# Bidirectional SSD plus attention block, then windowed grouped-query attention, 512 tokens

A Trainium2 kernel in Tile, and a series of changes to it. Each change is traced through the code, then its result is given.

The kernel runs a block in which a bidirectional state-space scan (`ssd`, two groups of four heads) and windowed attention (`project`, `attend`, four head pairs) feed one output projection, followed by feed-forward layers and a second, grouped-query attention block. PE does the matmuls and transposes into eight one-bank PSUM tags handed out in rings (`PA`, `PT`, `PS`, `PO`); V and the activation engine drain them, GP takes SBUF-only products, and the sync queue loads weights and biases. Precision is kept by splitting operands into an F32R part and its remainder and adding two or three products. SBUF tiles come from small slot rings such as SN (nine), ST (three) and SP (two); a slot passes on once every access of its earlier tile is done, and semaphores are generated from the tile accesses. The residual stream lives in four `x[tb]` tiles, which `residual` updates and `store` writes to `out`.

## The inputs

The reference program's inputs, by name, type and shape:

~~~text
x: float32 [1, 512, 1024]
c: float32 [1, 1024]
ctx: float32 [1, 256, 1024]
c_ctx: float32 [1024]
ada_w: float32 [1, 1024, 6144]
ada_b: float32 [1, 6144]
norm1_w: float32 [1, 1024]
w_in: float32 [1, 1024, 3088]
rpb: float32 [1, 8, 15, 31]
ssd_conv_w: float32 [1, 3, 1024]
ssd_conv_b: float32 [1, 1024]
dt_bias: float32 [1, 2, 8]
a_log: float32 [1, 2, 8]
ssd_d: float32 [1, 8]
ssd_norm_w: float32 [1, 512]
w_out: float32 [1, 1024, 1024]
norm2_w: float32 [1, 1024]
ffn_w_up: float32 [1, 1024, 5632]
ffn_conv_w: float32 [1, 3, 2816]
ffn_conv_b: float32 [1, 2816]
ffn_w_down: float32 [1, 2816, 1024]
final_norm_w: float32 [1024]
c_2: float32 [1, 1024]
rel_bias_2: float32 [32, 16]
att_w_qkv_2: float32 [1, 1024, 1536]
att_w_o_2: float32 [1, 1024, 1024]
att_sink_2: float32 [1, 16]
ret_w_in_2: float32 [0, 1024, 6144]
ret_w_o_2: float32 [0, 2048, 1024]
ret_decay_fwd_2: float32 [0, 4]
ret_decay_bwd_2: float32 [0, 4]
ada_w_2: float32 [1, 1024, 6144]
ada_b_2: float32 [1, 6144]
mix_norm_pre_2: float32 [1, 1024]
mix_norm_post_2: float32 [1, 1024]
ffn_norm_pre_2: float32 [1, 1024]
ffn_norm_post_2: float32 [1, 1024]
ffn_w_in_2: float32 [1, 1024, 5632]
ffn_w_out_2: float32 [1, 2816, 1024]
~~~

## The kernel

This version passes the check below. Parts that the changes do not touch are left out, as marked.

~~~python
import os
from contextlib import ExitStack
import itertools
import numpy as np
import concourse.bass as bass
from concourse import mybir
from concourse._compat import with_exitstack
from concourse.masks import make_identity
F32 = mybir.dt.float32
F32R = mybir.dt.float32r
AF = mybir.ActivationFunctionType
ALU = mybir.AluOpType
PSUM = bass.MemoryType.PSUM
D = 1024
S = 512
LC = 256
NF = 22
NEG = -1e30
HEAD_SCALE = 0.125
COL_C, COL_CC, COL_C2 = 0, 8, 16
COL_N1, COL_N2, COL_MP, COL_FP = 24, 32, 40, 48
COL_B = 56
COL_B2 = 88
COL_CW, COL_CB = 120, 144
COL_FW, COL_FB = 152, 218
N_COLS = 256
ROW_G1, ROW_G2, ROW_G1_2, ROW_G2_2, ROW_MPOST, ROW_FPOST, ROW_FINAL, ROW_MISC = range(8)
BK0 = (0, 8, 24, 32)
BTYPE = (0, 1, 1, 2)
@with_exitstack
def tile_hybrid_then_windowed_gqa(ctx, tc, A, out, dbg=None):
    nc = tc.nc
    cp = ctx.enter_context(tc.tile_pool(name="cp", bufs=1))
    wp = ctx.enter_context(tc.tile_pool(name="wp", bufs=2))
    hp_ = ctx.enter_context(tc.tile_pool(name="hp", bufs=1))
    ctr = [0]
    def nm(base):
        ctr[0] += 1
        return f"{base}{ctr[0]}"
    def slots(pool, tag, bufs):
        def f(dt=F32, n=512):
            return pool.tile([128, n], dt, tag=tag, name=nm(tag), bufs=bufs)
        return f
    def H():
        return [hp_.tile([128, 8, S], F32R, tag=t, name=nm(t)) for t in ("hh", "hl")]
    SM, SS = slots(cp, "sm", 24), slots(cp, "ss", 3)
    ADA = slots(wp, "ada", 2)
    WH, WL = slots(wp, "wh", 4), slots(wp, "wl", 4)
    pp_ = ctx.enter_context(tc.tile_pool(name="ps", bufs=1, space=PSUM, reuse_waits="tile"))
    banks = [slots(pp_, f"bank{i}", 1) for i in range(8)]
    pst = {}
    def psum(**roles):
        for r, ids in roles.items():
            ring = itertools.cycle(ids)
            pst[r] = lambda ring=ring: banks[next(ring)]()
    PA = lambda: pst["pa"]()
    PT = lambda: pst["pt"]()
    PS = lambda: pst["s"]()
    PO = lambda: pst["po"]()
    psum(pa=(0, 1, 2, 3), pt=(4, 5), po=(6, 7))
    def CT(n, dt=F32, base="c"):
        k = nm(base)
        return cp.tile([128, n], dt, tag=k, name=k)
# ... lines 64 to 66 left out
    V = nc.vector
    GP = nc.gpsimd
    def mm3(o, lh, ll, rh, rl, start, stop):
        mm(o, lh, rh, start=start, stop=False)
        mm(o, lh, rl, start=False, stop=False)
        mm(o, ll, rh, start=False, stop=stop)
    jobs = []
    XB = [(2048, 256), (2560, 128), (2816, 128)]
# ... lines 75 to 97 left out
    def fetch(i):
        src, k0, nk, pieces = plan[i]
        raw = wp.tile([128, 1024], F32, tag="wr", name=nm("wr"), bufs=3)
        c0, n = pieces[0]
        if n == D:
            home = A[src][128 * k0:128 * k0 + 128, :]
        elif n == 128:
            home = A[src + "_tiles"][c0 // 128]
        else:
            home = A[f"{src}_{c0}"][k0 // nk]
        nc.sync.dma_start(out=raw, in_=home)
        raws.append(raw)
    def load_w(src, k0, nk, pieces, room=None):
        i = taken[0]
        assert plan[i] == (src, k0, nk, pieces), (plan[i], src, k0, nk, pieces)
# ... lines 113 to 130 left out
    a1 = mix.enter_context(tc.tile_pool(name="a1", bufs=1))
    first = ExitStack()
    p1 = first.enter_context(tc.tile_pool(name="p1", bufs=1, side="right"))
    SA, HC, SB, SN, ST = slots(a1, "a", 8), slots(a1, "hc", 8), slots(p1, "b", 13), slots(p1, "n", 9), slots(p1, "t", 3)
    SR, KL = slots(p1, "r", 3), slots(p1, "kl", 2)
    SC, SP, SEL = slots(p1, "sc", 2), slots(p1, "sp", 2), slots(p1, "sel", 2)
# ... lines 137 to 146 left out
    def ada1(j):
        def load(t, a):
            nc.sync.dma_start(out=t, in_=A["ada1"][j, :, a:a + t.shape[1]])
            return t
        a, b, c = load(ADA(n=1024), 0), load(SN(), 1024), load(SN(), 1536)
        return [a[:, 256 * k:256 * k + 256] for k in range(4)] + [t[:, 256 * k:256 * k + 256] for t in (b, c) for k in range(2)]
# ... lines 153 to 168 left out
    V.tensor_scalar(cb1, col[:, COL_B + 8:COL_B + 16], 1.0, None, op0=ALU.add)
    def rstd_of(ss, n):
        ms = SM(n=2)
        V.tensor_scalar(ms[:, 0:1], ss, 1.0 / n, 1e-6, op0=ALU.mult, op1=ALU.add)
        GP.tensor_tensor(ms[:, 1:2], ms[:, 0:1], mhalf, op=ALU.pow)
        return ms[:, 1:2]
    def stats(halves, junk):
        ss = SM(n=4)
        for a in range(2):
            act(junk(), halves[a], AF.Square, accum_out=ss[:, a:a + 1])
        V.tensor_add(ss[:, 2:3], ss[:, 0:1], ss[:, 1:2])
        return rstd_of(ss[:, 2:3], D)
    def gemv(src, c0, ci):
        acc = wp.tile([128, 1024], F32, tag="acc", name=nm("acc"), bufs=1)
        for k in range(8):
            raw = ADA(n=1024)
            nc.sync.dma_start(out=raw, in_=src[128 * k:128 * k + 128, c0:c0 + D])
            if k == 0:
                V.tensor_scalar(acc, raw, csil[:, ci + k:ci + k + 1], None, op0=ALU.mult)
            else:
                V.scalar_tensor_tensor(acc, raw, csil[:, ci + k:ci + k + 1], acc, op0=ALU.mult, op1=ALU.add)
            yield
        return acc
    def halved(acc):
        hi, lo = WH(F32R, 1024), WL(F32R, 1024)
        act(hi, acc, AF.Copy)
        V.tensor_sub(lo, acc, hi)
        return hi, lo
    def sum_rows(p, parts, a):
        for t in parts:
            mm(p, onesr, t[:, a:a + 512], start=t is parts[0], stop=t is parts[1])
    def gemv_cols(acc, bank):
        parts, cols, junk = halved(acc), SS(n=20), ADA(n=1024)
        for a in range(0, D, 512):
            p = bank()
            sum_rows(p, parts, a)
            for f in range(4):
                o = 128 * f
                V.tensor_tensor_reduce(junk[:, a + o:a + o + 128], p[:, o:o + 128], ident, 1.0, 0.0, ALU.mult, ALU.add,
                                       cols[:, a // 128 + f:a // 128 + f + 1])
        return cols[:, 0:8]
    def brow(r, c0=0, n=D):
        return A["rows"][r:r + 1, c0:c0 + n].broadcast_to([128, n])
    def mod_job(o, src, c_sh, c_sc, ci, b_sh, b_sc, w, bank):
        acc = yield from gemv(src, c_sh, ci)
        V.tensor_add(o[:, 0:8], gemv_cols(acc, bank), col[:, b_sh:b_sh + 8])
        acc = yield from gemv(src, c_sc, ci)
        V.scalar_tensor_tensor(o[:, 8:16], gemv_cols(acc, bank), 1.0, col[:, b_sc:b_sc + 8], op0=ALU.add, op1=ALU.add)
        V.tensor_mul(o[:, 8:16], o[:, 8:16], col[:, w:w + 8])
    def gate_job(g, src, c0, ci, rb, rw, bank):
        acc = yield from gemv(src, c0, ci)
        b = ADA(n=1024)
# ... lines 221 to 230 left out
    def step_jobs():
        while jobs:
            try:
                next(jobs[0])
                return
            except StopIteration:
                jobs.pop(0)
    def finish_jobs():
        while jobs:
            step_jobs()
    cs32 = SEL(n=256).rearrange("p (k m) -> p k m", k=8)
    V.memset(cs32, 0.0)
    V.tensor_copy(cs32[:, :, 0:2], csil[:, 0:16].rearrange("p (v k) -> p k v", v=2))
    def normed(rows):
        n, ss = len(rows), SS(n=20)
        for i, t in enumerate(rows):
            act(SR(), t[0], AF.Square, accum_out=ss[:, i:i + 1])
            V.tensor_tensor_reduce(SR(), t[1], t[1], 1.0, 0.0, ALU.mult, ALU.add, ss[:, n + i:n + i + 1])
        r = ss[:, 2 * n:3 * n]
        V.tensor_add(r, ss[:, 0:n], ss[:, n:2 * n])
        V.tensor_scalar(r, r, 1.0 / D, 1e-6, op0=ALU.mult, op1=ALU.add)
        GP.tensor_tensor(ss[:, 3 * n:4 * n], r, mhalf.to_broadcast([128, n]), op=ALU.pow)
        for a in range(2):
            for i, t in enumerate(rows):
                V.tensor_scalar(t[a], t[a], ss[:, 3 * n + i:3 * n + i + 1], None, op0=ALU.mult)
# ... lines 256 to 259 left out
    def gemv2(j):
        pm = PO()
        for k in range(8):
            g = slice(32 * (k % 4), 32 * (k % 4) + 32)
            mm(pm[g, 0:256], cs32[:, k, :], adas[j][k], start=k < 4, stop=k >= 4)
        return pm
    def columns(j, pm):
        row, sums = ST(), SM(n=4)
        V.tensor_copy(row[:, 0:256], pm[:, 0:256])
        for q in range(2):
            tr(pm[:, 256 + 128 * q:384 + 128 * q], row[:, 128 * q:128 * q + 128], ident)
        V.tensor_reduce(sums.rearrange("p (q v) -> p q v", q=2),
                        pm[:, 256:512].rearrange("p (q g v) -> p q v g", q=2, g=4)[:, :, 0:2, :],
                        axis=mybir.AxisListType.X, op=ALU.add)
        V.tensor_scalar(m1[:, 0, j, :], sums[:, 0:2], cb1[:, j:j + 1], col[:, COL_N1 + j:COL_N1 + j + 1],
                        op0=ALU.add, op1=ALU.mult)
        V.tensor_scalar(m1[:, 1, j, :], sums[:, 2:4], col[:, COL_B + j:COL_B + j + 1], None, op0=ALU.add)
    def features(rows, j, v, hi, lo, n):
        px, full = PT(), ST()
        for tb, r in enumerate(rows):
            tr(px[:, 128 * tb:128 * tb + 128], r[j // 4][:, 128 * (j % 4):128 * (j % 4) + 128], ident)
        sb = dict(scale=m1[:, 0, j, v:v + 1], bias=m1[:, 1, j, v:v + 1])
        act(full[:, :n], px[:, :n], AF.Identity, **sb)
        V.tensor_copy(hi, full[:, :n])
        V.tensor_sub(lo, full[:, :n], hi)
    def ctx_features(j):
        t = HC(F32R)
        features(cx, j, 1, t[:, 0:256], t[:, 256:512], LC)
        hch.append(t[:, 0:256])
        hcl.append(t[:, 256:512])
# ... lines 290 to 317 left out
    def conv_silu(p, n, ft, dst):
        w = [col[:, COL_CW + 8 * t + ft:COL_CW + 8 * t + ft + 1] for t in range(3)]
        act(dst, p[:, :n], AF.Identity, scale=w[1], bias=col[:, COL_CB + ft:COL_CB + ft + 1])
        V.scalar_tensor_tensor(dst[:, 1:n], p[:, 0:n - 1], w[0], dst[:, 1:n], op0=ALU.mult, op1=ALU.add)
        V.scalar_tensor_tensor(dst[:, 0:n - 1], p[:, 1:n], w[2], dst[:, 0:n - 1], op0=ALU.mult, op1=ALU.add)
        act(dst, dst, AF.Silu)
    def wide_tile(W, c0, hh, hl, n=S, w=None):
        wh, wl = w or load_w(W, 0, 8, [(c0, 128)])
        p = PA()
        for k in range(8):
            mm3(p[:, :n], wh[:, k, :], wl[:, k, :], hh[k][:, :n], hl[k][:, :n], k == 0, k == 7)
        return p, (wh, wl)
# ... lines 330 to 337 left out
    tri, cosT, sinT = (a1.tile([128, 512], F32, tag=t, name=t) for t in ("tri", "cosT", "sinT"))
# ... lines 339 to 345 left out
    g1, mod2 = a1.tile([128, D], F32, tag="g1", name="g1"), CT(16, base="mod")
# ... lines 347 to 372 left out
    V.tensor_scalar(ea, misc[:, 16:32], -1.0, None, op0=ALU.mult)
    act(dts[:, 288:400], dts[:, 288:400], AF.Exp, scale=-1.0)
    V.tensor_scalar(s_, u, 2.0, None, op0=ALU.add)
    V.reciprocal(s_, s_)
    V.tensor_mul(s_, s_, u)
    V.tensor_mul(u, s_, s_)
    V.tensor_scalar(q, u, 1.0 / 19, None, op0=ALU.mult)
    for d in (17, 15, 13, 11, 9, 7, 5, 3):
        V.scalar_tensor_tensor(q, q, 1.0 / d, u, op0=ALU.add, op1=ALU.mult)
    V.scalar_tensor_tensor(q, q, 1.0, s_, op0=ALU.add, op1=ALU.mult)
    V.tensor_scalar(raw, raw, 0.0, None, op0=ALU.max)
    dt = CT(96, base="dtv")
    V.scalar_tensor_tensor(dt, q, 2.0, raw, op0=ALU.mult, op1=ALU.add)
    dA = CT(96, base="dA")
    V.scalar_tensor_tensor(dA.rearrange("p (c d) -> p c d", c=6), dt.rearrange("p (c d) -> p c d", c=6), -1.0,
                           ea[:, None, :].to_broadcast([128, 6, 16]), op0=ALU.mult, op1=ALU.mult)
    dA4 = dA.rearrange("p (c d h) -> p c d h", c=6, d=2)
    dt4 = dt.rearrange("p (c d h) -> p c d h", c=6, d=2)
# ... lines 391 to 394 left out
    for ft in xbc_order:
        w = load_w("w_in", 0, 8, [(2048 + 128 * ft, 128)])
        if ft not in xbc:
            p, _ = wide_tile(None, 0, hTh, hTl, w=w)
            xbc[ft] = SB()
            conv_silu(p, S, ft, xbc[ft])
        if ft < 6:
            p, _ = wide_tile(None, 0, hch, hcl, LC, w=w)
            if len(xbcc) % 2 == 0:
                tcx = SN()
            dst = tcx[:, 256 * (len(xbcc) % 2):256 * (len(xbcc) % 2) + 256]
            conv_silu(p, LC, ft, dst)
            xbcc[ft] = dst
    if dbg:
        dbg("xbc7", xbc[7])
    pe = PT()
    mm(pe[:, 0:32].rearrange("p (c h) -> p c h", c=4), Tf, dA4[:, 0:4, 0, :], start=True, stop=True)
    mm(pe[:, 32:64].rearrange("p (c h) -> p c h", c=4), Tb, dA4[:, 0:4, 1, :], start=True, stop=True)
    for a, U, d, c_far, c_near in ((64, Uf, 0, 5, 4), (112, Ub, 1, 4, 5)):
        mm(pe[:, a:a + 32].rearrange("p (c h) -> p c h", c=4), U, dA4[:, 0:4, d, :], start=True, stop=True)
        mm(pe[:, a + 8 * c_far:a + 8 * c_far + 8], U, dA4[:, c_far, d, :], start=True, stop=True)
        mm(pe[:, a + 8 * c_near:a + 8 * c_near + 8], U, dA4[:, c_near, d, :], start=True, stop=False)
        mm(pe[:, a + 8 * c_near:a + 8 * c_near + 8], ones, dA4[:, c_far, d, :], start=False, stop=True)
    mm(pe[:, 160:224], ones, dA[:, 0:64], start=True, stop=True)
    ex = CT(224, base="ex")
    act(ex, pe[:, :224], AF.Exp)
    cum = ex[:, 0:64].rearrange("p (d c h) -> p d c h", d=2, c=4)
    tot = ex[:, 160:224].rearrange("p (c d h) -> p c d h", c=4, d=2)
    wend = CT(96, base="wend")
    wv = wend.rearrange("p (d c h) -> p d c h", d=2, c=6)
    for d in range(2):
        V.tensor_mul(wv[:, d], ex[:, 64 + 48 * d:112 + 48 * d].rearrange("p (c h) -> p c h", c=6), dt4[:, :, d, :])
    both = ST()
    for g in range(2):
        src = pe[:, 0:64].rearrange("p (a h) -> p a h", h=8)[:, :, 4 * g:4 * g + 4]
        for i in range(4):
            V.tensor_scalar(both[:, 128 * g + 32 * i:128 * g + 32 * i + 32].rearrange("p (a e) -> p a e", e=4), src,
                            1.0 if i < 2 else -1.0, None, op0=ALU.mult)
    p = PT()
    for g in range(2):
        tr(p[:, 128 * g:128 * g + 128], both[:, 128 * g:128 * g + 128], ident)
    left, right, t = CT(256, F32R, base="lf"), [SA(F32R), SA(F32R)], ST()
    four = lambda t, r: t[r, :].rearrange("p (e i) -> p e i", e=4)
    top, second, low, last = slice(0, 64), slice(32, 64), slice(64, 128), slice(96, 128)
    mask = lambda r: grp[r, 0:4, None].to_broadcast([r.stop - r.start, 4, 128])
    for g in range(2):
        gs = slice(128 * g, 128 * g + 128)
        wide_cum = lambda r: p[r, None, gs].to_broadcast([r.stop - r.start, 4, 128])
        act(left[top, gs], ones[top, :], AF.Copy)
        V.tensor_copy(left[low, gs], p[low, gs])
        V.tensor_sub(left[last, gs], p[last, gs], left[last, gs])
        V.tensor_tensor(four(right[g], top), wide_cum(top), mask(top), op=ALU.mult)
        V.tensor_tensor(four(t, second), wide_cum(second), four(right[g], second), op=ALU.subtract)
        V.tensor_tensor(four(right[g], second), four(t, second), mask(second), op=ALU.mult)
        act(four(right[g], low), mask(low), AF.Copy)
    hd = lambda t, h: t.rearrange("p (h d) -> p h d", h=h)
    xc, bc = [], SN()
    for c in range(2):
        cs = slice(128 * c, 128 * c + 128)
        p = PT()
        for f in range(4):
            tr(p[:, 128 * f:128 * f + 128], xbcc[f][:, cs], ident)
        t = SN()
        act(t, p, AF.Copy)
        xc.append(t)
    p = PT()
    for c in range(2):
        for f in range(2):
            o = 256 * c + 128 * f
            tr(p[:, o:o + 128], xbcc[4 + f][:, 128 * c:128 * c + 128], ident)
    V.tensor_copy(bc, p)
    h0 = []
    for d in range(2):
        ws = []
        for c in range(2):
            t = ST()
            V.tensor_tensor(hd(t, 8), hd(xc[c], 8), wv[:, d, 4 + c, :, None].to_broadcast([128, 8, 64]), op=ALU.mult)
            ws.append(t)
        p = PT()
        for g in range(2):
            for c in range(2):
                mm(p[:, 256 * g:256 * g + 256], bc[:, 256 * c + 128 * g:256 * c + 128 * g + 128],
                   ws[c][:, 256 * g:256 * g + 256], start=c == 0, stop=c == 1)
        h = SN()
        act(h, p, AF.Copy)
        h0.append(h)
# ... lines 481 to 484 left out
    def ssd(g):
        gh = slice(4 * g, 4 * g + 4)
        xn = []
        for c2 in range(2):
            p = PT()
            for i in range(2):
                for f in range(2):
                    c = 2 * c2 + i
                    tr(p[:, 256 * i + 128 * f:256 * i + 128 * f + 128],
                       xbc[2 * g + f][:, 128 * c:128 * c + 128], ident)
            t = SN()
            act(t, p, AF.Copy)
            xn += [t[:, 0:256], t[:, 256:512]]
        p = PT()
        for c in range(4):
            tr(p[:, 128 * c:128 * c + 128], xbc[4 + g][:, 128 * c:128 * c + 128], ident)
        bn = SN()
        V.tensor_copy(bn, p)
        hin = [[None] * 4 for _ in range(2)]
        for d in range(2):
            hin[d][3 * d] = h0[d][:, 256 * g:256 * g + 256]
        for i in range(3):
            w, p, h2 = ST(), PT(), SN()
            for d in range(2):
                c = (i, 3 - i)[d]
                cs = slice(256 * d, 256 * d + 256)
                V.tensor_tensor(hd(w[:, cs], 4), hd(xn[c], 4), wv[:, d, c, gh, None].to_broadcast([128, 4, 64]),
                                 op=ALU.mult)
                mm(p[:, cs], bn[:, 128 * c:128 * c + 128], w[:, cs], start=True, stop=True)
                V.tensor_tensor(hd(h2[:, cs], 4), hd(hin[d][c], 4), tot[:, c, d, gh, None].to_broadcast([128, 4, 64]),
                                op=ALU.mult)
                hin[d][(i + 1, 2 - i)[d]] = h2[:, cs]
            V.tensor_add(h2, p, h2)
        for c in range(4):
            tk = slice(128 * c, 128 * c + 128)
            seg = []
            for d in range(2):
                sel, p = SEL(F32R, 128), PS()
                act(sel, left[:, 128 * g:128 * g + 128], AF.Copy, scale=grp[:, 4 + 4 * d + c:5 + 4 * d + c])
                mm(p, sel, right[g], start=True, stop=True)
                seg.append(p)
            E = SC()
            act(E, seg[0], AF.Relu, scale=-1.0)
            V.scalar_tensor_tensor(E, seg[1], 0.0, E, op0=ALU.min, op1=ALU.subtract)
            act(E, E, AF.Exp)
            w1, w2_ = SP(), SP()
            for t, T, d in ((w1, Tf, 0), (w2_, Tb, 1)):
                GP.tensor_tensor(hd(t, 4), T[:, None, :].to_broadcast([128, 4, 128]),
                                 dt4[:, c, d, gh, None].to_broadcast([128, 4, 128]), op=ALU.mult)
            GP.tensor_tensor(w1, w1, w2_, op=ALU.add)
            p = PT()
            mm(p[:, :128], xbc[4 + g][:, tk], xbc[6 + g][:, tk], start=True, stop=True)
            V.tensor_tensor(hd(E, 4), hd(E, 4), p[:, None, :128].to_broadcast([128, 4, 128]), op=ALU.mult)
            V.tensor_mul(E, E, w1)
            if g == 0:
                ys.append(SA())
            y = ys[c][:, 256 * g:256 * g + 256]
            GP.tensor_tensor(hd(y, 4), hd(xn[c], 4),
                             misc[:, 32 + 4 * g:36 + 4 * g, None].to_broadcast([128, 4, 64]), op=ALU.mult)
            if c % 2 == 0:
                ydd = PO()
            yd = ydd[:, 256 * (c % 2):256 * (c % 2) + 256]
            for h in range(4):
                mm(yd[:, 64 * h:64 * h + 64], E[:, 128 * h:128 * h + 128], xn[c][:, 64 * h:64 * h + 64],
                   start=True, stop=True)
            V.tensor_add(y, yd, y)
            p = PS()
            for d in range(2):
                mm(p[:, 256 * d:256 * d + 256], xbc[6 + g][:, tk], hin[d][c], start=True, stop=True)
            t = ST()
            V.tensor_tensor(t.rearrange("p (d h e) -> p d h e", d=2, h=4), p.rearrange("p (d h e) -> p d h e", d=2, h=4),
                            cum[:, :, c, gh, None].to_broadcast([128, 2, 4, 64]), op=ALU.mult)
            V.tensor_add(y, y, t[:, 0:256])
            V.tensor_add(y, y, t[:, 256:512])
    yTh, yTl = [], []
    def ssd_out():
        nwrow = SR()
        nc.sync.dma_start(out=nwrow, in_=brow(ROW_MISC, 0, 512))
        ws = [load_w("w_in", 2 * kc, 2, [(1536, 512)]) for kc in range(4)]
        ps = []
        for tb in range(4):
            t = slice(128 * tb, 128 * tb + 128)
            ps.append(PA())
            for k in range(8):
                wh, wl = ws[k // 2]
                mm3(ps[tb], hTh[k][:, t], hTl[k][:, t], wh[:, k % 2, :], wl[:, k % 2, :], k == 0, k == 7)
        for c in range(4):
            y, z = ys[c], SN()
            act(z, ps[c], AF.Silu)
            V.tensor_mul(y, y, z)
            ss = SM(n=2)
            act(z, y, AF.Square, accum_out=ss[:, 0:1])
            r = rstd_of(ss[:, 0:1], 512)
            V.scalar_tensor_tensor(y, y, r, nwrow, op0=ALU.mult, op1=ALU.mult)
            if dbg:
                dbg(f"y{c}", y)
            p = PT()
            for f in range(4):
                tr(p[:, 128 * f:128 * f + 128], y[:, 128 * f:128 * f + 128], ident)
            hi, lo = [(HC, SA)[c // 2](F32R) for _ in range(2)]
            act(hi, p, AF.Copy)
            V.tensor_sub(lo, p, hi)
            yTh.append(hi)
            yTl.append(lo)
    cr = lambda t: t.rearrange("p (r c) -> p c r", r=8)
    rc = lambda t: t.rearrange("p (c r) -> p c r", r=8)
    def rope(p):
        sw, t = SR(), SR()
        for b in range(4):
            o = 32 * (b ^ 1)
            act(rc(sw[32 * b:32 * b + 32, :]), cr(p[o:o + 32, :]), AF.Copy)
        V.tensor_tensor(rc(t), cr(p), rc(cosT), op=ALU.mult)
        V.tensor_mul(sw, sw, sinT)
        GP.tensor_tensor(t, t, sw, op=ALU.add)
        return t
    def values(p):
        t = SN(F32R)
        v, src = t.rearrange("p (j s d) -> p j s d", j=4, s=2), p.rearrange("p (j d) -> p j d", j=4)
        act(v[:, :, 0, :], src, AF.Copy)
        V.tensor_sub(v[:, :, 1, :], src, v[:, :, 0, :])
        return [t[:, 0:256], t[:, 256:512]]
    atT = []
    def project(hp):
        kp, w = wide_tile("w_in", 512 + 128 * hp, hTh, hTl)
        kcp, _ = wide_tile(None, 0, hch, hcl, LC, w=w)
        k = rope(kp)
        kk, kl = [SB(F32R), SB(F32R)], [SB(F32R), SB(F32R)]
        kc, kcl = SB(F32R), KL(F32R)
        for i in range(2):
            own, other = slice(64 * i, 64 * i + 64), slice(64 - 64 * i, 128 - 64 * i)
            ci = slice(256 * i, 256 * i + 256)
            for o in (own, other):
                act(kk[i][o, :], k[own, :], AF.Copy)
                act(kc[o, ci], kcp[own, :LC], AF.Copy)
            V.tensor_sub(kl[i][own, :], k[own, :], kk[i][own, :])
            V.tensor_sub(kcl[own, ci], kcp[own, :LC], kc[own, ci])
            act(kl[i][other, :], kl[i][own, :], AF.Copy)
            act(kcl[other, ci], kcl[own, ci], AF.Copy)
        qp, _ = wide_tile("w_in", 128 * hp, hTh, hTl)
        q = rope(qp)
        q2 = [SB(F32R), SB(F32R)]
        for i in range(2):
            own, other = slice(64 * i, 64 * i + 64), slice(64 - 64 * i, 128 - 64 * i)
            act(q2[i][own, :], q[own, :], AF.Copy, scale=HEAD_SCALE)
            V.scalar_tensor_tensor(q2[i][other, :], q[own, :], HEAD_SCALE, q2[i][own, :].bitcast(F32),
                                   op0=ALU.mult, op1=ALU.subtract)
        vp, w = wide_tile("w_in", 1024 + 128 * hp, hTh, hTl)
        vcp, _ = wide_tile(None, 0, hch, hcl, LC, w=w)
        vT, vcT = SR(), SR()
        act(rc(vT), cr(vp), AF.Copy)
        V.tensor_copy(vcT[:, :LC], vcp[:, :LC])
        return q2, kk, kl, kc, kcl, vT, vcT
    def attend(hp, ops):
        q2, kk, kl, kc, kcl, vT, vcT = ops
        vw = []
        for b2 in range(2):
            p = PA()
            for i in range(4):
                a = 8 * BK0[2 * b2 + i // 2] + 128 * (i % 2)
                tr(p[:, 128 * i:128 * i + 128], vT[:, a:a + 128], ident)
            for c in range(2):
                vw.append(values(p[:, 256 * c:256 * c + 256]))
        p = PA()
        for i in range(2):
            tr(p[:, 128 * i:128 * i + 128], vcT[:, 128 * i:128 * i + 128], ident)
        vc = values(p[:, :256])
        an, b2 = a1.tile([128, 512], F32, tag="tri", name=nm("an")), SN()
        nc.sync.dma_start(out=b2.rearrange("p (h k) -> p h k", h=2),
                          in_=A["bias1"][2 * hp:2 * hp + 2, 2].rearrange("h p k -> p h k"))
        for i in range(2):
            h = 2 * hp + i
            b1 = SN()
            nc.sync.dma_start(out=b1.rearrange("p (t k) -> p t k", t=2),
                              in_=A["bias1"][h, 0:2].rearrange("t p k -> p t k"))
            bias = (b1[:, 0:256], b1[:, 256:512], b2[:, 256 * i:256 * i + 256])
            po, st = PO(), SS(n=20)
            for b in range(4):
                s = PS()
                qa = q2[i][:, 128 * b:128 * b + 128]
                w, ci = slice(8 * BK0[b], 8 * BK0[b] + 256), slice(256 * i, 256 * i + 256)
                for o, hi, lo in ((slice(0, 256), kk[i][:, w], kl[i][:, w]), (slice(256, 512), kc[:, ci], kcl[:, ci])):
                    mm(s[:, o], qa, hi, start=True, stop=False)
                    mm(s[:, o], qa, lo, start=False, stop=True)
                sc = SC()
                V.tensor_tensor_reduce(sc[:, 0:256], s[:, 0:256], bias[BTYPE[b]], -1.0, 3e38, ALU.add, ALU.min,
                                       st[:, b:b + 1])
                V.tensor_tensor_reduce(sc[:, 256:512], s[:, 256:512], zeros.to_broadcast([128, 256]), -1.0,
                                       st[:, b:b + 1], ALU.add, ALU.min, st[:, 4 + b:5 + b])
                act(sc, sc, AF.Exp, scale=-1.0, bias=st[:, 4 + b:5 + b], accum_out=st[:, 8 + b:9 + b])
                pt = PT()
                for j in range(4):
                    tr(pt[:, 128 * j:128 * j + 128], sc[:, 128 * j:128 * j + 128], ident)
                hi, lo = SP(F32R), ST(F32R)
                act(hi, pt, AF.Copy)
                V.tensor_sub(lo, pt, hi)
                o = po[:, 128 * b:128 * b + 128]
                for j in range(4):
                    v = (vw[b][j] if j < 2 else vc[j - 2])[:, 128 * i:128 * i + 128]
                    c = slice(128 * j, 128 * j + 128)
                    mm(o, hi[:, c], v, start=j == 0, stop=False, skip_group_check=True)
                    mm(o[:, 0:64], lo[:, c], v[:, 0:64], start=False, stop=j == 3, skip_group_check=True)
            parts, a = po.rearrange("p (b s d) -> p b s d", b=4, s=2), an.rearrange("p (b e d) -> p b e d", b=4, e=2)[:, :, i, :]
            act(a, parts[:, :, 1, :], AF.Copy)
            V.tensor_tensor(a, parts[:, :, 0, :], a, op=ALU.add)
            V.reciprocal(st[:, 12:16], st[:, 8:12])
            V.tensor_tensor(a, a, st[:, 12:16, None].to_broadcast([128, 4, 64]), op=ALU.mult)
        if dbg:
            dbg(f"an{hp}", an)
        p = PT()
        for b in range(4):
            tr(p[:, 128 * b:128 * b + 128], an[:, 128 * b:128 * b + 128], ident)
        hi, lo = [(SA, HC)[hp // 2](F32R) for _ in range(2)]
        act(cr(hi), rc(p), AF.Copy)
        V.tensor_tensor(cr(lo), rc(p), cr(hi), op=ALU.subtract)
        atT.append((hi, lo))
    ssd(0)
    ops = project(0)
    ssd(1)
    for hp in range(4):
        attend(hp, ops)
        if hp < 3:
            ops = project(hp + 1)
    ssd_out()
    finish_jobs()
    first.close()
    xp = ctx.enter_context(tc.tile_pool(name="xp", bufs=1, side="right", reuse_waits="tile"))
    x = []
    for tb in range(4):
        t = xp.tile([128, D], F32, tag=f"x{tb}", name=f"x{tb}")
        nc.sync.dma_start(out=t, in_=A["x"][128 * tb:128 * tb + 128, :])
        x.append(t)
    two, third = ADA, slots(xp, "ada3", 1)
    ada_ring = itertools.cycle((two, two, third))
    ADA = lambda dt=F32, n=512: next(ada_ring)(dt, n)
    XT, GATE, XN, TM = slots(xp, "xt", 3), slots(xp, "gate", 2), slots(xp, "xn", 6), slots(xp, "tm", 2)
    junk_ = xp.tile([128, 512], F32, tag="jk", name="jk")
    JK = lambda: junk_
    psum(pa=(0, 6, 4, 5), pt=(1, 2, 3, 7))
    late = []
    def tick(n):
        for item in late:
            item[0] -= n
        while late and late[0][0] <= 0:
            late.pop(0)[1]()
    def nat_out(src, lhs, evac, ks, after=None, room=None, roomy=2):
        early = len(ks) - max(4, roomy)
        ps = [[PT(), PT()], [PT(), PT()], [PA(), PA()], [PA(), PA()]]
        def step(tb, k, w, start, stop, cols=(0, 1)):
            lh, ll = lhs(tb, k)
            for l, r in ((lh, w[0]), (lh, w[1]), (ll, w[0])):
                for a in cols:
                    mm(ps[tb][a], l, r[a], start=start and l is lh and r is w[0],
                       stop=stop and l is ll)
        def row_w(k, room=None):
            w = load_w(src, k, 1, [(0, D)], room)
            return w if room else [halves(t[:, 0, :]) for t in w]
        lead = []
        if early <= 4:
            for i, k in enumerate(ks[:early]):
                lead.append(row_w(k))
                step(0, k, lead[i], i == 0, False)
        for i, k in enumerate(ks[:early]):
            w = lead[i] if lead else row_w(k)
            for tb in range(1 if lead else 0, 4):
                step(tb, k, w, i == 0, False)
        for k in ks[early:]:
            lhs(0, k)
        last = [(k, row_w(k, room if k in ks[len(ks) - roomy:] else None)) for k in ks[early:]]
        for tb in range(4):
            for a in range(2):
                for k, w in last:
                    step(tb, k, w, False, k == ks[-1], (a,))
                    tick(0.5)
                evac(tb, a, ps[tb][a])
            if after:
                after(tb)
    def lhs_mix(tb, k):
        t = slice(128 * tb, 128 * tb + 128)
        if k < 4:
            return atT[k][0][:, t], atT[k][1][:, t]
        f = slice(128 * (k - 4), 128 * (k - 3))
        return yTh[tb][:, f], yTl[tb][:, f]
    def residual(g):
        def f(tb, a, p):
            cs = slice(512 * a, 512 * a + 512)
            t = XT()
            V.tensor_mul(t, p, g[:, cs])
            V.tensor_add(x[tb][:, cs], x[tb][:, cs], t)
        return f
    def halves(t):
        return [t[:, 0:512], t[:, 512:1024]]
    def to_hT(mod, row=None):
        h, wts = [], []
        def fill(tb):
            if tb == 0:
                h.extend(H())
                if row is not None:
                    wts.append(ADA(n=1024))
                    nc.sync.dma_start(out=wts[0], in_=brow(row))
            t = slice(128 * tb, 128 * tb + 128)
            n = [XN(), XN()]
            xs = halves(x[tb])
            if row is None:
                r = stats(xs, JK)
                act(n[1], xs[1], AF.Copy, scale=r)
                V.tensor_scalar(n[0], xs[0], r, None, op0=ALU.mult)
                late.append([5, lambda: turn(n, t)])
                return
            xw, ss = [XN(), XN()], SM(n=8)
            for a in range(2):
                GP.tensor_tensor(xw[a], xs[a], wts[0][:, 512 * a:512 * a + 512], op=ALU.mult)
            for i, src in enumerate((xs, xw)):
                for a in range(2):
                    act(JK(), src[a], AF.Square, accum_out=ss[:, 2 * i + a:2 * i + a + 1])
            V.tensor_add(ss[:, 4:6], ss[:, 0:4:2], ss[:, 1:4:2])
            V.tensor_scalar(ss[:, 4:6], ss[:, 4:6], 1.0 / D, None, op0=ALU.mult)
            V.tensor_scalar(ss[:, 6:7], ss[:, 4:5], 1e-6, None, op0=ALU.add)
            V.scalar_tensor_tensor(ss[:, 7:8], ss[:, 6:7], 1e-6, ss[:, 5:6], op0=ALU.mult, op1=ALU.add)
            r = SM(n=2)
            GP.tensor_tensor(r, ss[:, 6:8], mhalf.to_broadcast([128, 2]), op=ALU.pow)
            act(n[1], xw[1], AF.Copy, scale=r[:, 1:2])
            V.tensor_scalar(n[0], xw[0], r[:, 1:2], None, op0=ALU.mult)
            late.append([7 if tb == 0 else 5, lambda: turn(n, t)])
            for a in range(2):
                act(xs[a], xw[a], AF.Copy, scale=r[:, 0:1])
        def turn(n, t):
            for a in range(2):
                p, full = PT(), TM()
                for i in range(4):
                    tr(p[:, 128 * i:128 * i + 128], n[a][:, 128 * i:128 * i + 128], ident)
                for i in range(4):
                    k = 4 * a + i
                    act(full[:, 128 * i:128 * i + 128], p[:, 128 * i:128 * i + 128], AF.Identity,
                        scale=mod[:, 8 + k:9 + k], bias=mod[:, k:k + 1])
                hh, hl = (u[:, 4 * a:4 * a + 4, t] for u in h)
                f = full.rearrange("p (k n) -> p k n", k=4)
                V.tensor_copy(hh, f)
                V.tensor_sub(hl, f, hh)
        return h, fill
    hT, fill = to_hT(mod2)
    wo = mix.enter_context(tc.tile_pool(name="wo", bufs=1))
# ... lines 826 to 829 left out
    def wide(W, hh, hl, cols, use):
        ps, ws = [], []
        for half in range(2):
            t = slice(256 * half, 256 * half + 256)
            for i in range(4):
                if half == 0:
# ... lines 836 to 840 left out
                if half:
                    use(i, ps[i])
                else:
                    tick(2 if i < 3 else 99)
        for i in range(4, len(cols)):
            p, _ = wide_tile(W, cols[i], [hh[:, k, :] for k in range(8)], [hl[:, k, :] for k in range(8)])
            use(i, p)
    def ffn(Wu, Wd, hT, conv, evac, after=None):
        es = ExitStack()
        fp = es.enter_context(tc.tile_pool(name=nm("ffn"), bufs=1, reuse_waits="tile"))
        ACT_ = slots(fp, "act", 30)
        actT = {}
        def use(i, p):
            ft = 2 * (i // 4) + i % 2
            if i % 4 < 2:
                g = ACT_()
                if conv:
                    w = [col[:, COL_FW + NF * t + ft:COL_FW + NF * t + ft + 1] for t in range(3)]
                    act(g, p, AF.Identity, scale=w[1], bias=col[:, COL_FB + ft:COL_FB + ft + 1])
                    V.scalar_tensor_tensor(g[:, 1:S], p[:, 0:S - 1], w[0], g[:, 1:S], op0=ALU.mult, op1=ALU.add)
                    V.scalar_tensor_tensor(g[:, 0:S - 1], p[:, 1:S], w[2], g[:, 0:S - 1], op0=ALU.mult, op1=ALU.add)
                    act(g, g, AF.Silu)
                else:
                    act(g, p, AF.Silu)
                actT[ft] = g
# ... lines 866 to 870 left out
        def lhs(tb, k):
            if k not in split:
                hi, lo = ACT_(F32R), ACT_(F32R)
                act(hi, actT[k], AF.Copy)
                V.tensor_sub(lo, actT[k], hi)
                split[k] = (hi, lo)
            hi, lo = split[k]
            return hi[:, 128 * tb:128 * tb + 128], lo[:, 128 * tb:128 * tb + 128]
# ... lines 879 to 889 left out
    ap_ = es.enter_context(tc.tile_pool(name="att2", bufs=1, reuse_waits="tile"))
    Q, VV, BI = slots(ap_, "q", 16), slots(ap_, "v", 2), slots(ap_, "bi", 2)
# ... lines 892 to 916 left out
    def head(h):
# ... lines 918 to 940 left out
        ph, pl = (ap_.tile([128, 4, 512], F32R, tag=f"on{a}", name=nm("p")).rearrange("p a b -> p (a b)")
# ... lines 942 to 1003 left out
    def lhs_o(tb, k):
        hi, lo = oT[k]
        c = slice(128 * tb, 128 * tb + 128)
        return hi[:, c], lo[:, c]
# ... lines 1008 to 1026 left out
    spare = [t[:, i, :] for t in (ap_.tile([128, 4, 512], F32R, tag=f"on{a}", name=f"wo{a}") for a in range(2))
# ... lines 1028 to 1032 left out
    def store(tb):
        for a in range(2):
            cs = slice(512 * a, 512 * a + 512)
            nc.sync.dma_start(out=out[128 * tb:128 * tb + 128, cs], in_=x[tb][:, cs])
# ... lines 1037 to 1039 left out
def _bucket(rel):
    n = abs(rel)
    b = n if n < 8 else 8 + sum(n >= e for e in (12, 16, 23, 32, 46, 64, 91))
    return b + (16 if rel > 0 else 0)
def _layout(inp):
    g = {k: np.asarray(v) for k, v in inp.items()}
    cols = np.zeros((N_COLS, 128), np.float32)
    def put(at, v):
        v = np.reshape(v, (-1, 128))
        cols[at:at + len(v)] = v
# ... lines 1050 to 1108 left out
    by_col = lambda m: np.tile(m.reshape(8, 64, 64).transpose(2, 1, 0).reshape(64, 512), (2, 1)).astype(np.float32)
# ... lines 1110 to 1114 left out
    def tiles(w, k):
        n = 1024 // k
        t = w.reshape(8 // k, k, 128, w.shape[1] // n, n).transpose(0, 3, 2, 1, 4)
        return t.reshape(-1, 128, 1024)
# ... lines 1119 to 1132 left out
def kernel(**inputs):
# ... lines 1134 to 1138 left out
    for name, a in _layout(inputs).items():
        a = np.ascontiguousarray(a)
        arrays[f"in_{name}"] = a
        aps[name] = nc.dram_tensor(f"in_{name}", a.shape, mybir.dt.from_np(a.dtype), kind="ExternalInput").ap()
    out = nc.dram_tensor("out_0", (S, D), F32, kind="ExternalOutput").ap()
# ... lines 1144 to 1148 left out
~~~

## The check

Each version is built for the chip and then run in the instruction-level simulator with its race detector on. The run must end, and the outputs must be finite and agree with the reference within bounds. A version can fail by a data race (a PSUM bank conflict among them), a semaphore race, a deadlock, NaN or inf, wrong values, a read of memory that it has not written, or a refusal by the build. The simulator fills memory that was never written with NaN and refuses most reads of bytes that still belong to an earlier tile. Tile gives a tile its slot at its first write; tiles of one tag take their slots in the order in which the code first writes them, while other ready work may be reordered; a deadlock over slots is found when the kernel is built.

## Change 1, to the kernel above

~~~diff
--- before.py
+++ after.py
@@ -603,7 +603,6 @@
         act(v[:, :, 0, :], src, AF.Copy)
         V.tensor_sub(v[:, :, 1, :], src, v[:, :, 0, :])
         return [t[:, 0:256], t[:, 256:512]]
-    atT = []
     def project(hp):
         kp, w = wide_tile("w_in", 512 + 128 * hp, hTh, hTl)
         kcp, _ = wide_tile(None, 0, hch, hcl, LC, w=w)
@@ -633,31 +632,37 @@
         vT, vcT = SR(), SR()
         act(rc(vT), cr(vp), AF.Copy)
         V.tensor_copy(vcT[:, :LC], vcp[:, :LC])
-        return q2, kk, kl, kc, kcl, vT, vcT
-    def attend(hp, ops):
-        q2, kk, kl, kc, kcl, vT, vcT = ops
         vw = []
         for b2 in range(2):
             p = PA()
             for i in range(4):
                 a = 8 * BK0[2 * b2 + i // 2] + 128 * (i % 2)
                 tr(p[:, 128 * i:128 * i + 128], vT[:, a:a + 128], ident)
-            for c in range(2):
-                vw.append(values(p[:, 256 * c:256 * c + 256]))
+            t = SN()
+            if b2:
+                V.tensor_copy(t, p)
+            else:
+                act(t, p, AF.Copy)
+            vw += [[t[:, 0:128], t[:, 128:256]], [t[:, 256:384], t[:, 384:512]]]
         p = PA()
         for i in range(2):
             tr(p[:, 128 * i:128 * i + 128], vcT[:, 128 * i:128 * i + 128], ident)
-        vc = values(p[:, :256])
-        an, b2 = a1.tile([128, 512], F32, tag="tri", name=nm("an")), SN()
-        nc.sync.dma_start(out=b2.rearrange("p (h k) -> p h k", h=2),
-                          in_=A["bias1"][2 * hp:2 * hp + 2, 2].rearrange("h p k -> p h k"))
+        vcr = SN()
+        V.tensor_copy(vcr[:, :256], p[:, :256])
+        vc = [vcr[:, 0:128], vcr[:, 128:256]]
+        return q2, kk, kl, kc, kcl, vw, vc
+    atT = []
+    def attend(hp, ops):
+        q2, kk, kl, kc, kcl, vw, vc = ops
+        an, po2 = ST(), PO()
         for i in range(2):
             h = 2 * hp + i
-            b1 = SN()
+            b1, b2 = SN(), SN()
             nc.sync.dma_start(out=b1.rearrange("p (t k) -> p t k", t=2),
                               in_=A["bias1"][h, 0:2].rearrange("t p k -> p t k"))
-            bias = (b1[:, 0:256], b1[:, 256:512], b2[:, 256 * i:256 * i + 256])
-            po, st = PO(), SS(n=20)
+            nc.sync.dma_start(out=b2[:, 0:256], in_=A["bias1"][h, 2])
+            bias = (b1[:, 0:256], b1[:, 256:512], b2[:, 0:256])
+            po, st = po2[:, 256 * i:256 * i + 256], SS(n=20)
             for b in range(4):
                 s = PS()
                 qa = q2[i][:, 128 * b:128 * b + 128]
@@ -674,20 +679,15 @@
                 pt = PT()
                 for j in range(4):
                     tr(pt[:, 128 * j:128 * j + 128], sc[:, 128 * j:128 * j + 128], ident)
-                hi, lo = SP(F32R), ST(F32R)
-                act(hi, pt, AF.Copy)
-                V.tensor_sub(lo, pt, hi)
-                o = po[:, 128 * b:128 * b + 128]
+                P = SP()
+                act(P, pt, AF.Copy)
+                o = po[:, 64 * b:64 * b + 64]
                 for j in range(4):
-                    v = (vw[b][j] if j < 2 else vc[j - 2])[:, 128 * i:128 * i + 128]
-                    c = slice(128 * j, 128 * j + 128)
-                    mm(o, hi[:, c], v, start=j == 0, stop=False, skip_group_check=True)
-                    mm(o[:, 0:64], lo[:, c], v[:, 0:64], start=False, stop=j == 3, skip_group_check=True)
-            parts, a = po.rearrange("p (b s d) -> p b s d", b=4, s=2), an.rearrange("p (b e d) -> p b e d", b=4, e=2)[:, :, i, :]
-            act(a, parts[:, :, 1, :], AF.Copy)
-            V.tensor_tensor(a, parts[:, :, 0, :], a, op=ALU.add)
+                    vsrc = vw[b][j] if j < 2 else vc[j - 2]
+                    mm(o, P[:, 128 * j:128 * j + 128], vsrc[:, 64 * i:64 * i + 64], start=j == 0, stop=j == 3)
             V.reciprocal(st[:, 12:16], st[:, 8:12])
-            V.tensor_tensor(a, a, st[:, 12:16, None].to_broadcast([128, 4, 64]), op=ALU.mult)
+            V.tensor_tensor(an.rearrange("p (b e d) -> p b e d", b=4, e=2)[:, :, i, :], hd(po, 4),
+                            st[:, 12:16, None].to_broadcast([128, 4, 64]), op=ALU.mult)
         if dbg:
             dbg(f"an{hp}", an)
         p = PT()
~~~

The change moves the value transposes from attend into project, replaces the F32R high and low halves of values and probabilities with single F32 tiles, and accumulates both heads in po2. Two things are to be checked: whether each 64-column accumulation group in po2 keeps its sums while the bank's other groups start, and whether the nine SN slots hold vw and vcr alongside everything ssd(1) keeps live.

`po2` is one [128, 512] F32 bank; head i, block b owns the 64 columns from 256i + 64b, eight disjoint ranges. Each gets four matmuls with `start=j == 0, stop=j == 3`. Accesses of one tile in one bank keep code order, so a group has its fourth addition before the next `start`. That start, the Trainium skill's PSUM page states, clears written-bits over the bank and leaves data, so finished sums stay readable. `P` and `vsrc` are both F32.

Before `ssd(1)`, SN holds two `h0` tiles, two behind `vw`, and `vcr`: five. Two `xn` tiles, `bn` and the first `h2` make nine. The second `h2` can take the slot of `bn`, whose last readers, the i = 2 matmuls, need only `w` and the PT bank (`pt=(4, 5)` in the last `psum` call printed before `ssd`) that the first `V.tensor_add(h2, p, h2)` frees. The third can take that of `h0[0]`, last read by the c = 0, d = 0 matmul on `hin[d][c]`, which needs no later `h2`. In `attend(0)`, four bias tiles beside three make seven.

Verdict: it passes the check.

Result: the version passed the check.

## Change 2, on top of change 1

This one passes the check and is taken as given; some later changes start from it.

~~~diff
--- before.py
+++ after.py
@@ -597,12 +597,6 @@
         V.tensor_mul(sw, sw, sinT)
         GP.tensor_tensor(t, t, sw, op=ALU.add)
         return t
-    def values(p):
-        t = SN(F32R)
-        v, src = t.rearrange("p (j s d) -> p j s d", j=4, s=2), p.rearrange("p (j d) -> p j d", j=4)
-        act(v[:, :, 0, :], src, AF.Copy)
-        V.tensor_sub(v[:, :, 1, :], src, v[:, :, 0, :])
-        return [t[:, 0:256], t[:, 256:512]]
     def project(hp):
         kp, w = wide_tile("w_in", 512 + 128 * hp, hTh, hTl)
         kcp, _ = wide_tile(None, 0, hch, hcl, LC, w=w)
~~~

## Change 3, on top of change 2

~~~diff
--- before.py
+++ after.py
@@ -769,6 +769,7 @@
         return [t[:, 0:512], t[:, 512:1024]]
     def to_hT(mod, row=None):
         h, wts = [], []
+        rx = CT(4, base="rx")
         def fill(tb):
             if tb == 0:
                 h.extend(H())
@@ -779,28 +780,23 @@
             n = [XN(), XN()]
             xs = halves(x[tb])
             if row is None:
-                r = stats(xs, JK)
-                act(n[1], xs[1], AF.Copy, scale=r)
-                V.tensor_scalar(n[0], xs[0], r, None, op0=ALU.mult)
-                late.append([5, lambda: turn(n, t)])
-                return
-            xw, ss = [XN(), XN()], SM(n=8)
-            for a in range(2):
-                GP.tensor_tensor(xw[a], xs[a], wts[0][:, 512 * a:512 * a + 512], op=ALU.mult)
-            for i, src in enumerate((xs, xw)):
+                src, r = xs, stats(xs, JK)
+            else:
+                src = n
                 for a in range(2):
-                    act(JK(), src[a], AF.Square, accum_out=ss[:, 2 * i + a:2 * i + a + 1])
-            V.tensor_add(ss[:, 4:6], ss[:, 0:4:2], ss[:, 1:4:2])
-            V.tensor_scalar(ss[:, 4:6], ss[:, 4:6], 1.0 / D, None, op0=ALU.mult)
-            V.tensor_scalar(ss[:, 6:7], ss[:, 4:5], 1e-6, None, op0=ALU.add)
-            V.scalar_tensor_tensor(ss[:, 7:8], ss[:, 6:7], 1e-6, ss[:, 5:6], op0=ALU.mult, op1=ALU.add)
-            r = SM(n=2)
-            GP.tensor_tensor(r, ss[:, 6:8], mhalf.to_broadcast([128, 2]), op=ALU.pow)
-            act(n[1], xw[1], AF.Copy, scale=r[:, 1:2])
-            V.tensor_scalar(n[0], xw[0], r[:, 1:2], None, op0=ALU.mult)
-            late.append([7 if tb == 0 else 5, lambda: turn(n, t)])
-            for a in range(2):
-                act(xs[a], xw[a], AF.Copy, scale=r[:, 0:1])
+                    GP.tensor_tensor(n[a], xs[a], wts[0][:, 512 * a:512 * a + 512], op=ALU.mult)
+                r1 = stats(xs, JK)
+                ss = SM(n=5)
+                for a in range(2):
+                    act(JK(), n[a], AF.Square, accum_out=ss[:, a:a + 1])
+                V.tensor_add(ss[:, 2:3], ss[:, 0:1], ss[:, 1:2])
+                V.scalar_tensor_tensor(ss[:, 3:4], ss[:, 2:3], r1, r1, op0=ALU.mult, op1=ALU.mult)
+                V.tensor_copy(rx[:, tb:tb + 1], r1)
+                r = SM(n=2)[:, 0:1]
+                V.tensor_mul(r, rstd_of(ss[:, 3:4], D), r1)
+            act(n[1], src[1], AF.Copy, scale=r)
+            V.tensor_scalar(n[0], src[0], r, None, op0=ALU.mult)
+            late.append([7 if row is not None and tb == 0 else 5, lambda: turn(n, t)])
         def turn(n, t):
             for a in range(2):
                 p, full = PT(), TM()
~~~

The change rewrites the row case of to_hT to form the weighted rows in n, combine two reciprocal norms into r, store r1 in rx, and drop the write of scaled rows into xs. Two things are to be checked: whether x[tb] holds after fill the values that later residual additions and store need, and whether r equals the combined scale of both normalisations for the rows in n.

`xs = halves(x[tb])` are views of the residual tile itself. In the version it starts from, the row branch ends with `act(xs[a], xw[a], AF.Copy, scale=r[:, 0:1])`, which replaces both halves of `x[tb]` by the normalised, weighted row. The new branch only reads `xs`, in `GP.tensor_tensor` and in `stats(xs, JK)`; every weighted or scaled row goes to the XN tiles in `n`. The scale is kept by `V.tensor_copy(rx[:, tb:tb + 1], r1)`, but `rx` is local to `to_hT`, which returns `h, fill`, and neither `fill` nor `turn` reads it. After `fill`, `x[tb]` still holds the raw stream.

For `r`, `ss[:, 3:4]` is the sum of squares of `n` times `r1` twice, so `rstd_of(ss[:, 3:4], D)` is the second norm's factor, and times `r1` it is the combined scale. The rows given to `turn` are right.

The residual path is not. Later branches are added to values that lack the factor `r1` per token and the weight per column, and `store` sends `x[tb]` to `out`, so the output is wrong.

Verdict: it gives wrong values.

Result: the version gave wrong values.

~~~text
output 0 (1, 512, 1024): relative error 9.593e-02 (under 2e-2 is asked for); farthest at (0, 57, 213): 3.4924075603485107 for 1.3997067213058472
~~~

## Change 4, on top of change 2

~~~diff
--- before.py
+++ after.py
@@ -425,28 +425,22 @@
     for d in range(2):
         V.tensor_mul(wv[:, d], ex[:, 64 + 48 * d:112 + 48 * d].rearrange("p (c h) -> p c h", c=6), dt4[:, :, d, :])
     both = ST()
-    for g in range(2):
-        src = pe[:, 0:64].rearrange("p (a h) -> p a h", h=8)[:, :, 4 * g:4 * g + 4]
-        for i in range(4):
-            V.tensor_scalar(both[:, 128 * g + 32 * i:128 * g + 32 * i + 32].rearrange("p (a e) -> p a e", e=4), src,
-                            1.0 if i < 2 else -1.0, None, op0=ALU.mult)
+    V.tensor_copy(both[:, 0:64], pe[:, 0:64])
+    V.tensor_scalar(both[:, 64:128], pe[:, 0:64], -1.0, None, op0=ALU.mult)
     p = PT()
-    for g in range(2):
-        tr(p[:, 128 * g:128 * g + 128], both[:, 128 * g:128 * g + 128], ident)
+    tr(p[:, 0:128], both[:, 0:128], ident)
     left, right, t = CT(256, F32R, base="lf"), [SA(F32R), SA(F32R)], ST()
-    four = lambda t, r: t[r, :].rearrange("p (e i) -> p e i", e=4)
-    top, second, low, last = slice(0, 64), slice(32, 64), slice(64, 128), slice(96, 128)
-    mask = lambda r: grp[r, 0:4, None].to_broadcast([r.stop - r.start, 4, 128])
-    for g in range(2):
-        gs = slice(128 * g, 128 * g + 128)
-        wide_cum = lambda r: p[r, None, gs].to_broadcast([r.stop - r.start, 4, 128])
-        act(left[top, gs], ones[top, :], AF.Copy)
-        V.tensor_copy(left[low, gs], p[low, gs])
-        V.tensor_sub(left[last, gs], p[last, gs], left[last, gs])
-        V.tensor_tensor(four(right[g], top), wide_cum(top), mask(top), op=ALU.mult)
-        V.tensor_tensor(four(t, second), wide_cum(second), four(right[g], second), op=ALU.subtract)
-        V.tensor_tensor(four(right[g], second), four(t, second), mask(second), op=ALU.mult)
-        act(four(right[g], low), mask(low), AF.Copy)
+    four = lambda t, rows: t[rows, :].rearrange("p (e i) -> p e i", e=4)
+    top, low = slice(0, 64), slice(64, 128)
+    V.tensor_copy(left[low, 0:128], p[low, 0:128])
+    V.tensor_sub(left[low, 128:256], p[low, 0:128], left[low, 0:128])
+    cum4, grp4 = p[top, None, 0:128].to_broadcast([64, 4, 128]), grp[top, 0:4, None].to_broadcast([64, 4, 128])
+    V.tensor_tensor(four(right[0], top), cum4, grp4, op=ALU.mult)
+    V.tensor_tensor(four(t, top), cum4, four(right[0], top), op=ALU.subtract)
+    V.tensor_tensor(four(right[1], top), four(t, top), grp4, op=ALU.mult)
+    for i in range(2):
+        V.tensor_copy(left[top, 128 * i:128 * i + 128], ones[top, :])
+        V.tensor_copy(four(right[i], low), grp[low, 0:4, None].to_broadcast([64, 4, 128]))
     hd = lambda t, h: t.rearrange("p (h d) -> p h d", h=h)
     xc, bc = [], SN()
     for c in range(2):
@@ -468,7 +462,7 @@
         ws = []
         for c in range(2):
             t = ST()
-            V.tensor_tensor(hd(t, 8), hd(xc[c], 8), wv[:, d, 4 + c, :, None].to_broadcast([128, 8, 64]), op=ALU.mult)
+            GP.tensor_tensor(hd(t, 8), hd(xc[c], 8), wv[:, d, 4 + c, :, None].to_broadcast([128, 8, 64]), op=ALU.mult)
             ws.append(t)
         p = PT()
         for g in range(2):
@@ -508,7 +502,7 @@
             for d in range(2):
                 c = (i, 3 - i)[d]
                 cs = slice(256 * d, 256 * d + 256)
-                V.tensor_tensor(hd(w[:, cs], 4), hd(xn[c], 4), wv[:, d, c, gh, None].to_broadcast([128, 4, 64]),
+                GP.tensor_tensor(hd(w[:, cs], 4), hd(xn[c], 4), wv[:, d, c, gh, None].to_broadcast([128, 4, 64]),
                                  op=ALU.mult)
                 mm(p[:, cs], bn[:, 128 * c:128 * c + 128], w[:, cs], start=True, stop=True)
                 V.tensor_tensor(hd(h2[:, cs], 4), hd(hin[d][c], 4), tot[:, c, d, gh, None].to_broadcast([128, 4, 64]),
~~~

The change builds left and right from one 128-row transpose, with rounded parts at index 0 and remainders at index 1, and moves two multiplications to GP. Two things are to be checked: whether ssd(g), pairing left[:, 128 * g:128 * g + 128] with right[g], obtains the full segment sums for group g, and whether the masks in grp match the row order now in both.

The new lines fill `left` and `right` by precision. Index 0 gets F32R roundings, as in `V.tensor_copy(left[low, 0:128], p[low, 0:128])`; index 1 gets the differences from them. `ssd(g)` still issues one product per direction, `mm(p, sel, right[g], start=True, stop=True)`, with `left[:, 128 * g:128 * g + 128]`. Group 0 sees rounded parts alone. Group 1 sees remainders alone: its segment sums are near zero, `act(E, E, AF.Exp)` gives about 1, and heads 4 to 7 lose their decay.

The row order is a second fault. The transpose of `both` used to hold pair a = 4d + c and head e of group g at row 4a + e of each 32 rows; copying `pe[:, 0:64]` puts head h at row 8a + h. `grp` is untouched, and the same four columns in `grp4` serve both `right` tiles, so eight heads fall on four. A selector for rows 4a to 4a + 3 now mixes pairs a // 2 and 4 + a // 2. Both faults enter the same matmul, already in `ssd(0)`.

The `GP` products touch SBUF only. The wrong `E` goes into `ys` and on to `out`.

Verdict: it gives wrong values.

Result: the version gave wrong values.

~~~text
output 0 (1, 512, 1024): relative error 6.140e-01 (under 2e-2 is asked for); farthest at (0, 314, 483): 13.820991516113281 for 0.2794228792190552
~~~

## Change 5, to the kernel above

~~~diff
--- before.py
+++ after.py
@@ -633,9 +633,6 @@
         vT, vcT = SR(), SR()
         act(rc(vT), cr(vp), AF.Copy)
         V.tensor_copy(vcT[:, :LC], vcp[:, :LC])
-        return q2, kk, kl, kc, kcl, vT, vcT
-    def attend(hp, ops):
-        q2, kk, kl, kc, kcl, vT, vcT = ops
         vw = []
         for b2 in range(2):
             p = PA()
@@ -648,6 +645,10 @@
         for i in range(2):
             tr(p[:, 128 * i:128 * i + 128], vcT[:, 128 * i:128 * i + 128], ident)
         vc = values(p[:, :256])
+        return q2, kk, kl, kc, kcl, vw, vc
+    atT = []
+    def attend(hp, ops):
+        q2, kk, kl, kc, kcl, vw, vc = ops
         an, b2 = a1.tile([128, 512], F32, tag="tri", name=nm("an")), SN()
         nc.sync.dma_start(out=b2.rearrange("p (h k) -> p h k", h=2),
                           in_=A["bias1"][2 * hp:2 * hp + 2, 2].rearrange("h p k -> p h k"))
~~~

The change moves the value transposes and the values calls from attend into project, which now returns vw and vc in place of vT and vcT. Two things are to be checked: whether the nine SN slots can hold the five tiles from values in project(0) together with all SN tiles live in ssd(1), and whether attend finds SN slots for b1 and b2 beside vw and vc.

Each `project` call now takes five SN tiles: `values` runs twice for each of two transposed banks and once for `vc`. `ssd(1)` follows `project(0)`. Two `h0` tiles are still live, since group 1 reads their second halves, so seven are held; the two `xn` tiles make nine, all of `slots(p1, "n", 9)`. The tenth is `bn`, first written by `V.tensor_copy(bn, p)`, and SN tiles are first written in code order.

None of the nine can go. `h0` waits for the products that write `h2`, SN tiles behind `bn`. `xn` waits for the `yd` matmuls; their `E` needs a PT product whose bank must first serve the `h2` loop, where every matmul reads `bn`. The five value tiles wait for `attend(0)`, whose `sc` needs `bias` from `b1` and `b2`, again SN tiles behind `bn`. The circle closes on `bn`.

Within `attend` the count alone fits: `b2` and two `b1` beside five make eight of nine. Those tiles are never reached, and the build stops in a deadlock over the tag of SN.

Verdict: it deadlocks.

Result: the version deadlocked.

~~~text
DeadlockException: Deadlock detected!
Tile sp371_1721 (needed by I-1723, InstTensorTensor from kernel.py::532) is waiting for a slot of tag 'sp' of pool 'p1' (bufs=2); all of that tag's slots are held by sp359_1685, sp370_1720.
Tile bank1368_1713 (needed by I-1715, InstMatmult from kernel.py::524) is waiting for a slot of tag 'bank1' of pool 'ps' (bufs=1); all of that tag's slots are held by bank1363_1701.
Tile sel377_1746 (needed by I-1748, InstActivation from kernel.py::523) is waiting for a slot of tag 'sel' of pool 'p1' (bufs=2); all of that tag's slots are held by sel367_1712, sel375_1742.
[cut]
~~~
